# A change to a kernel

A Trainium2 kernel in raw Bass. Each change is traced through the code before it is run; then its result is given, and at the end why.

## The inputs

From the reference program:

~~~python
D_MODEL = 1024
BATCH = 1
SEQ = 512
DEPTH = 1
DEC_BATCH = 8
DEC_SEQ = 1
PAST_LEN = 2048
PAGE_SIZE = 128
HEAD_DIM = 64
N_HEADS = 8
N_KV_HEADS = 2
GROUP = N_HEADS // N_KV_HEADS
ATTN_WIDTH = N_HEADS * HEAD_DIM
KV_WIDTH = N_KV_HEADS * HEAD_DIM
POOL_WIDTH = D_MODEL - ATTN_WIDTH
POOL_WINDOWS = (2, 4, 8, 16)
POOL_GROUP = POOL_WIDTH // len(POOL_WINDOWS)
POOL_BUF = max(POOL_WINDOWS) - 1
IN_WIDTH = ATTN_WIDTH + 2 * KV_WIDTH + POOL_WIDTH
WINDOW = 128
ATTN_BLOCK = 128
N_BUCKETS = 32
MAX_EXACT = 16
REL_MAX_DIST = 128
N_EXPERTS = 32
TOP_K = 4
D_FF = D_MODEL
SWIGLU_LIMIT = 7.0
SWIGLU_ALPHA = 1.702
MOE_BLOCK = 128
EPS = 1e-6
NEG_INF = -1e30
kernel_name = "hybrid_swa_pool_moe_adaln_step"
_drawn_inputs = setup_inputs
def setup_inputs(seed: int = 0) -> dict:
    key = jax.random.key(seed)
    ks = jax.random.split(key, 26)
    def nrm(k, shape, scale):
        return jax.random.normal(k, shape, jnp.float32) * scale
    W_BUF = min(WINDOW, PAST_LEN)
    D = D_MODEL
    return {
        'x_prompt': nrm(ks[0], (BATCH, SEQ, D), 1.0),
        'x_sample': nrm(ks[1], (DEC_BATCH, DEC_SEQ, D), 1.0),
        'cache_k': nrm(ks[2], (DEPTH, DEC_BATCH, W_BUF, N_KV_HEADS, HEAD_DIM), 1.0),
        'cache_v': nrm(ks[3], (DEPTH, DEC_BATCH, W_BUF, N_KV_HEADS, HEAD_DIM), 1.0),
        'state_pool': nrm(ks[4], (DEPTH, DEC_BATCH, POOL_BUF, POOL_WIDTH), 1.0),
        'c_prompt': nrm(ks[5], (BATCH, D), 1.0),
        'c_sample': nrm(ks[6], (DEC_BATCH, D), 1.0),
        'rel_bias': nrm(ks[7], (N_BUCKETS, N_HEADS), 0.5),
        'norm_mix': 1.0 + nrm(ks[8], (DEPTH, D), 0.1),
        'w_ada': nrm(ks[9], (DEPTH, D, 6 * D), D ** -0.5),
        'b_ada': nrm(ks[10], (DEPTH, 6 * D), 0.02),
        'w_in': nrm(ks[11], (DEPTH, D, IN_WIDTH), D ** -0.5),
        'q_norm': 1.0 + nrm(ks[12], (DEPTH, HEAD_DIM), 0.1),
        'k_norm': 1.0 + nrm(ks[13], (DEPTH, HEAD_DIM), 0.1),
        'sinks': nrm(ks[14], (DEPTH, N_HEADS), 1.0),
        'w_pool': nrm(ks[15], (DEPTH, len(POOL_WINDOWS), POOL_GROUP, POOL_GROUP), POOL_GROUP ** -0.5),
        'pool_scale': 0.5 + nrm(ks[16], (DEPTH, POOL_WIDTH), 0.1),
        'w_out': nrm(ks[17], (DEPTH, D, D), D ** -0.5),
        'norm_ffn': 1.0 + nrm(ks[18], (DEPTH, D), 0.1),
        'w_router': nrm(ks[19], (DEPTH, D, N_EXPERTS), D ** -0.5),
        'b_router': nrm(ks[20], (DEPTH, N_EXPERTS), 0.01),
        'w1': nrm(ks[21], (DEPTH, N_EXPERTS, D, 2 * D_FF), D ** -0.5),
        'b1': nrm(ks[22], (DEPTH, N_EXPERTS, 2 * D_FF), 0.01),
        'w2': nrm(ks[23], (DEPTH, N_EXPERTS, D_FF, D), D_FF ** -0.5),
        'b2': nrm(ks[24], (DEPTH, N_EXPERTS, D), 0.01),
    }
def setup_inputs(seed=0):
    import zlib
    import numpy as np
    out = dict(_drawn_inputs(seed))
    spreads = {}
    factors = {'b1': 8.0, 'b2': 8.0}
    for name, (base, spread) in spreads.items():
        noise = np.random.default_rng([zlib.crc32(name.encode()), seed]).standard_normal(out[name].shape)
        drawn = base * np.exp(spread * noise) if base else spread * noise
        out[name] = __import__('jax').numpy.asarray(drawn.astype(out[name].dtype))
    for name, factor in factors.items():
        out[name] = (out[name] * factor).astype(out[name].dtype)
    return out
~~~

## The kernel

This version passes the check below. Parts that the changes do not touch are left out, as marked.

~~~python
from contextlib import ExitStack
import numpy as np
import concourse.bass as bass
from concourse import mybir
from concourse.alu_op_type import AluOpType as ALU
ACT = mybir.ActivationFunctionType
AX_X = mybir.AxisListType.X
F32, F32R, BF16, I32, U32 = (mybir.dt.float32, mybir.dt.float32r, mybir.dt.bfloat16, mybir.dt.int32,
                             mybir.dt.uint32)
P = 128
D = 1024
SEQ, NS = 512, 8
TOK = SEQ + NS
# ... lines 14 to 18 left out
NE, TOPK, DFF = 32, 4, 1024
LIMIT, ALPHA, EPS, NEG = 7.0, 1.702, 1e-6, -1e30
TP = SEQ // P
TT = TP + 1
ROWS = [P] * TP + [NS]
TURN = [0, 1, 2, TP, 3]
KC = D // P
LINE = 3 * P - 1
UNITS, W1_UNITS = 12, 8
BIAS_BUFS = 3
RING = 13
ADA_SLOTS, ADA_MORE = 3, 3
ORDER = "CCBBCBDDADDBBCCDADCBDDADCBCBCBDD"
PINNED = 2
SPLIT = "AB"
CAP = {"A": 256, "B": 128, "C": 64, "D": 32}
ROWS_PER = {"A": 1, "B": 1, "C": 2, "D": 4}
HALVES = {"A": 4, "B": 2, "C": 1, "D": 1}
RANKED = list(range(PINNED)) + sorted(range(PINNED, NE), key=lambda p: "ABCD".index(ORDER[p]))
RANK_CAP = [CAP[ORDER[p]] for p in RANKED]
EXTRAS = 24
FAR = 4096
C_KEY, C_RANK, C_NO, C_SLOT = 0, NE, 2 * NE, 3 * NE
N_ROWS = 3 * NE + 256
# ... lines 43 to 48 left out
HB = counted([HALVES[c] for c in ORDER])
SB = counted([HALVES[c] if c in SPLIT else 0 for c in ORDER])
BB = counted([2 if c == "A" else 1 for c in ORDER])
GATHERED = [16 * sum(2 if c == "A" else 1 for c in ORDER[p % 2:p + 1:2]) for p in range(NE)]
def pe_order():
    units = []
# ... lines 55 to 61 stand in the diff
EARLY = [(1, u) for u in range(1, 5)]
LOADS = [(0, u) for u in range(UNITS)] + [unit for unit in pe_order() if unit[0] and unit not in EARLY]
FREED = [unit for unit in pe_order() if unit not in EARLY]
SLOT = {unit: n for n, unit in enumerate(LOADS[:RING])}
for after, unit in zip(FREED, LOADS[RING:]):
    SLOT[unit] = SLOT[after]
ALL_USED = NE * UNITS
SPLIT_UNITS = [unit for unit in pe_order() if ORDER[unit[0]] in SPLIT]
NTH = {unit: n for n, unit in enumerate(SPLIT_UNITS)}
HI = 4
def unit_dmas(p, u):
    return 2 if u < W1_UNITS and ORDER[p] == "A" else 1
def arrivals():
    total, at = [0] * RING, {}
    for unit in LOADS:
        total[SLOT[unit]] += 16 * unit_dmas(*unit)
# ... lines 78 to 83 stand in the diff
    return o["y_prompt"][0, t * P:(t + 1) * P, :] if t < TP else o["y_sample"].rearrange("b t d -> (b t) d")
class Record:
    pass
def build(nc, i, o):
    m = Record()
    m.i, m.o = i, o
    with ExitStack() as ctx:
        def sem(name):
            return ctx.enter_context(nc.semaphore(name))
        m.sem = sem
        def dram(name, shape, dt):
            return nc.dram_tensor(name, shape, dt).ap()
        base = (nc.sbuf_base + 63) // 64 * 64
        size = {F32: 4, F32R: 4, BF16: 2, I32: 4, U32: 4}
        def at(name, shape, dt, offset):
            return nc.alloc_sbuf_tensor_at(name, shape, dt, offset=offset)
        kept = [base]
        def small(name, shape, dt=F32):
# ... lines 102 to 108 stand in the diff
        m.found = small("found", [P, NE, TT, 5], BF16)
        m.cnt = small("cnt", [P, NE])
# ... lines 111 to 138 left out
        def ot(name, shape, dt=F32):
            t = at(name, shape, dt, over[0])
            over[0] += (int(np.prod(shape[1:])) * size[dt] + 31) // 32 * 32
            assert over[0] <= kept_end
            return t
        raw0 = (kept_end + 63) // 64 * 64
        SLOT_B = 2048 * 4
# ... lines 146 to 155 left out
        m.sp = at("sp", [NS * BUF, PW], F32, s3 + 2048)
# ... lines 157 to 231 left out
        e_at = [raw0 + RING * SLOT_B]
        def et(name, shape, dt=F32):
            t = at(name, shape, dt, e_at[0])
            e_at[0] += (int(np.prod(shape[1:])) * size[dt] + 31) // 32 * 32
            return t
# ... lines 237 to 239 left out
        m.ost = et("ost", [P, D])
        m.bt = et("bt", [12, BIAS_BUFS, 512], F32R)
        e_at[0] = max(e_at[0], H0 + 45696)
        m.sel = et("sel_sb", [12, 9, P], F32R)
        m.sel_row = et("sel_row", [12, 6], F32R)
        m.rows = et("rows_sb", [P, N_ROWS])
        m.offs = et("offs_sb", [P, 3])
        assert e_at[0] <= r0
        x0 = e_at[0]
# ... lines 249 to 252 left out
        aT0 = e_at[0]
        hi0, xTl0, aTl0 = raw0 + RING * SLOT_B, x0 + 3 * KC * P * 4, aT0 + 2 * KC * P * 4
# ... lines 255 to 264 left out
        m.slot_raw = ot("slot_raw", [P, 2])
        m.slot_tok = ot("slot_tok", [P, 6, 2], I32)
        m.slot_gate = ot("slot_gate", [P, 6, 2])
# ... lines 268 to 270 left out
        m.part = ot("part", [P, NE])
# ... lines 272 to 274 left out
        m.zero_e = ot("zero_e", [P, NE])
        m.ex = ot("ex", [P, NE])
        m.base = ot("base", [P, EXTRAS])
        m.eid = ot("eid", [P, NE + EXTRAS + 1], I32)
        m.warm = ot("warm", [P, 1])
# ... lines 280 to 291 stand in the diff
        m.modd = dram("modd", [4, 9, D], F32)
        m.bd = dram("bd", [NE, 12, 512], F32R)
        m.raw_in = [sem(f"raw_in{u}") for u in range(RING)]
        m.early_in = sem("early_in")
        m.x1_out, m.x1_last = sem("x1_out"), sem("x1_last")
# ... lines 297 to 300 left out
def head(nc, m):
    i, o, bank, sem = m.i, m.o, m.bank, m.sem
# ... lines 303 to 449 left out
    def tok(t):
        return slice(t * P, t * P + ROWS[t])
# ... lines 452 to 471 left out
    with nc.Block() as block:
        @block.sync
        def _(sp):
# ... lines 475 to 479 left out
            def load_ada(n):
                c, half = n // 2, n % 2
# ... lines 482 to 559 left out
        def _(gp):
            gp.memset(m.ident[:], 0.0).then_inc(s.pad_ready, 1)
            gp.wait_ge(s.pad_ready, 1)
            gp.affine_select(out=m.ident[:], in_=m.ident[:], compare_op=ALU.not_equal, fill=1.0, base=0,
                             pattern=[[-1, P]], channel_multiplier=1).then_inc(s.ident_ready, 1)
# ... lines 565 to 610 left out
            rows = m.bd.rearrange("e (s l) c -> e s l c", l=2)
# ... lines 612 to 662 left out
            gp.affine_select(out=m.tri[:], in_=m.tri[:], compare_op=ALU.is_ge, fill=0.0, base=0,
                             pattern=[[1, P]], channel_multiplier=-1).then_inc(s.r_init, 1)
            gp.wait_ge(s.r_init, 3)
            gp.iota(m.iota_e[:], pattern=[[1, NE]], base=0, channel_multiplier=0,
                    allow_small_or_imprecise_dtypes=True).then_inc(s.r_init, 1)
            gp.wait_ge(s.r_init, 4)
            gp.iota(m.tok_no[:], pattern=[[0, TT]], base=0, channel_multiplier=1,
                    allow_small_or_imprecise_dtypes=True).then_inc(s.r_init, 1)
# ... lines 671 to 894 left out
        def _(v):
# ... lines 896 to 1113 left out
            def place():
# ... lines 1115 to 1122 left out
            def mixed(t):
# ... lines 1124 to 1132 left out
                for a in range(parts):
                    cs = slice(D // parts * a, D // parts * (a + 1))
                    out = bank[4 + 2 * (t % 2) + a][0:R, :] if t < TP else bank[3][32 * a:32 * a + R, 256:512]
                    done = v.tensor_tensor(m.h2[0:R, n % 2, cs], out, gm[0:R, cs], ALU.mult)
# ... lines 1137 to 1172 left out
        def _(pe):
# ... lines 1174 to 1182 left out
            def ada(n):
                c, half = n // 2, n % 2
# ... lines 1185 to 1296 left out
            def score(t, banks=range(4)):
# ... lines 1298 to 1300 left out
                for j in banks:
# ... lines 1302 to 1310 left out
                    half = slice(64 * odd, 64 * odd + 64)
# ... lines 1312 to 1499 left out
def experts(nc, m):
    bank, i, o = m.bank, m.i, m.o
    sem = m.sem
    unit_used, gu_free = sem("unit_used"), sem("gu_free")
    gmin_ready, silu_ready, act_ready = sem("gmin_ready"), sem("silu_ready"), sem("act_ready")
    ta_tr, a_ev, tx_tr, x_ev = sem("ta_tr"), sem("a_ev"), sem("tx_tr"), sem("x_ev")
    al_done, xl_done, mid_used, hi_done, lo_done = (sem(n) for n in ("al_done", "xl_done", "mid_used", "hi_done",
                                                                     "lo_done"))
    idx_step = sem("idx_step")
    xg_in = [sem("xg_in_even"), sem("xg_in_odd")]
    idx_ready, pc_ready = sem("idx_ready"), sem("pc_ready")
    oh_ready, i_done = sem("oh_ready"), sem("i_done")
    bias_in = [sem(f"b12_in{n}") for n in range(BIAS_BUFS)]
    bias_used, out_ev, scat_done = sem("b12_used"), sem("out_ev"), sem("scat_done")
# ... lines 1514 to 1528 stand in the diff
        extra = eng.value_load(m.eid[0:1, NE + EXTRAS:NE + EXTRAS + 1], min_val=0, max_val=EXTRAS)
        with eng.Fori(0, EXTRAS // 4) as four:
            with eng.If(four * 4 < extra):
                with eng.Fori(0, 4) as q:
                    with eng.If(four * 4 + q < extra):
# ... lines 1534 to 1550 left out
    def out_rows(p, b):
        c = ORDER[p]
        if p == NE - 1:
            return m.gu[:, 1, 0:D // ROWS_PER[c]]
        if b:
            return m.gu[:, 1:3, :].rearrange("p a n -> p (a n)")
        return m.ost[:, 0:D // ROWS_PER[c]]
# ... lines 1558 to 1564 left out
    with nc.Block() as block:
        @block.sync
        def _(sp):
            m.load_unit(sp, 1, *EARLY[1])
            sp.wait_ge(m.x1_last, 2 * 16)
# ... lines 1570 to 1572 left out
            for n in range(UNITS + 1, len(LOADS)):
# ... lines 1574 to 1576 left out
                if p >= PINNED and not u:
                    e[p] = sp.value_load(m.eid[0:1, p:p + 1], min_val=0, max_val=NE - 1)
# ... lines 1579 to 1614 stand in the diff
            def load_bias(e, buf):
                gp.dma_start(m.bt[:, buf, :], m.bd[ds(e), :, :].rearrange("e r c -> (e r) c")).then_inc(bias_in[buf], 16)
# ... lines 1617 to 1633 left out
            def gather(p):
# ... lines 1635 to 1638 left out
                if p >= 2:
                    gp.wait_ge(tx_tr, HB[p - 1])
                for b in range(blocks(ORDER[p])):
                    gp.indirect_dma_start(m.xg[p % 2][:, b, 0:D // n], None, h2d_of[n],
                                          bass.IndirectOffsetOnAxis(ap=m.slot_tok[:, p % 6, b:b + 1], axis=0),
                                          bounds_check=limit[n], oob_is_err=False).then_inc(xg_in[p % 2], 16)
            def scatter(p):
                n = ROWS_PER[ORDER[p]]
                for b in range(blocks(ORDER[p])):
                    k = BB[p] + b
                    gp.wait_ge(out_ev, k + 1)
                    if k:
                        gp.wait_ge(scat_done, 16 * k)
                    gp.indirect_dma_start(yd_of[n],
                                          bass.IndirectOffsetOnAxis(ap=m.slot_tok[:, p % 6, b:b + 1], axis=0),
                                          out_rows(p, b), None, bounds_check=limit[n], oob_is_err=False,
                                          compute_op=ALU.add).then_inc(scat_done, 16)
# ... lines 1656 to 1667 left out
                pick_static(p)
            gp.wait_ge(xg_init, 3)
# ... lines 1670 to 1679 stand in the diff
                gp.sem_inc(gathers, 1)
                load_bias(e, 0)
                gp.wait_ge(i_done, x + (NE + 1))
                gp.tensor_copy(m.bcol[:], m.base[:, ds(x)]).then_inc(pc_ready, 1)
                copy_columns(e, 0)
                gp.wait_ge(idx_ready, x + (NE + 1))
                gp.wait_ge(tx_tr, x * 2 + HB[NE])
                gp.sem_inc(gathers, 1)
# ... lines 1688 to 1705 stand in the diff
                k, n = x_place(c, g)
                to = (m.xTh if split else m.xT)[buf]
                act.wait_ge(tx_tr, before + g + 1)
                nc.scalar.copy(to[:, k:k + n, :].rearrange("p k n -> p (k n)"), bank[6][:, 0:n * P]).then_inc(x_ev, 1)
            def take_act(c, h, before, split):
                k, n = act_place(c, h)
                to = m.aTh if split else m.aT
                act.wait_ge(ta_tr, before + h + 1)
                nc.scalar.activation(to[:, k:k + n, :].rearrange("p k n -> p (k n)"), bank[7][:, 0:n * P],
                                     ACT.Copy, scale=1.0 / ALPHA).then_inc(a_ev, 1)
            def swish(c, h, before):
                gate = gate_up(c, h)[2]
                act.wait_ge(gmin_ready, before + h + 1)
                nc.scalar.activation(gate, gate, ACT.Silu, scale=ALPHA).then_inc(silu_ready, 1)
            def gated(p):
                if p < 0:
                    return
                c = ORDER[p]
# ... lines 1724 to 1730 stand in the diff
                        w = src.shape[-1]
                        done = nc.scalar.activation(out_rows(p, b)[:, n * w:(n + 1) * w], src, ACT.Copy,
                                                    scale=m.slot_gate[:, p % 6, b:b + 1])
                    done.then_inc(out_ev, 1)
            high_count = [0]
            def high_to(place):
                while high_count[0] < len(SPLIT_UNITS) and USED[SPLIT_UNITS[high_count[0]]] <= place:
                    n = high_count[0]
                    slot = SLOT[SPLIT_UNITS[n]]
                    act.wait_ge(m.raw_in[slot], ARRIVED[SPLIT_UNITS[n]])
                    for h in range(2):
                        if not n + h:
                            act.wait_ge(unit_used, USED[EARLY[-1]])
                        if n >= 2:
                            act.wait_ge(*((unit_used, USED[SPLIT_UNITS[n - 2]]) if h else (mid_used, n - 1)))
# ... lines 1746 to 1751 left out
            def last_act(p, n):
                if p >= 0:
                    c = ORDER[p]
                    h = (2 if c == "A" else 0) + n
                    if h < HALVES[c]:
                        take_act(c, h, HB[p], c in SPLIT)
# ... lines 1758 to 1760 left out
            for p in range(NE):
                c = ORDER[p]
                if c == "A":
# ... lines 1764 to 1775 left out
                    take_act(c, 1, HB[p], True)
                    high_to(USED[p, 6] + 2)
                    static_x(p + 1, 0)
                    high_to(USED[p, 7] + 2)
# ... lines 1780 to 1785 stand in the diff
                last_act(p - 1, 1)
                for g in range(4):
                    high_to(USED[p, 4 + g] + 2)
                    static_x(p + 1, g)
                for h in range(HALVES[c]):
                    swish(c, h, HB[p])
                if p:
# ... lines 1793 to 1800 stand in the diff
                for h in range(2):
                    swish("B", h, x * 2 + HB[NE])
# ... lines 1803 to 1813 stand in the diff
        def _(v):
            steps = [0]
            def step(ins):
                ins.then_inc(rank_step, 1)
# ... lines 1818 to 1821 left out
            def one_hot(p):
# ... lines 1823 to 1831 left out
                if parts == 1:
                    v.tensor_tensor(m.oh[:, :, 0:n], at.unsqueeze(2).to_broadcast([P, TT, n]),
                                    slot.unsqueeze(1).to_broadcast([P, TT, n]), ALU.is_equal).then_inc(oh_ready, 1)
                else:
                    shape = [P, TT, parts, n]
                    v.tensor_tensor(m.oh[:, :, 0:P].rearrange("p t (q n) -> p t q n", q=parts),
                                    at.unsqueeze(2).unsqueeze(3).to_broadcast(shape),
                                    slot.unsqueeze(1).unsqueeze(2).to_broadcast(shape),
                                    ALU.is_equal).then_inc(oh_ready, 1)
            def indices(p):
# ... lines 1842 to 1845 left out
                v.wait_ge(i_done, p + 2 if p else 1)
# ... lines 1847 to 1852 stand in the diff
                if count > 1:
                    v.tensor_reduce(m.slot_gate[:, buf, 0:b], found[:, :, 2:5], AX_X, ALU.add)
# ... lines 1855 to 1860 stand in the diff
                v.tensor_scalar(gate, g, LIMIT, None, ALU.min).then_inc(gmin_ready, 1)
                v.wait_ge(ta_tr, before + first)
                v.tensor_scalar(up, u, LIMIT, -LIMIT, ALU.min, ALU.max).then_inc(gu_free, 1)
            def glu(c, h, before):
                _, _, gate, up = gate_up(c, h)
                v.wait_ge(gu_free, before + h + 1)
                v.wait_ge(silu_ready, before + h + 1)
                v.scalar_tensor_tensor(up, up, 1.0, gate, ALU.add, ALU.mult).then_inc(act_ready, 1)
            def swiglu(p, first, place):
                c = ORDER[p]
                v.wait_ge(unit_used, place)
                if p >= 2 and ORDER[p - 2] == "A" and c in "AB":
                    v.wait_ge(scat_done, 16 * BB[p - 1])
                if c in SPLIT:
                    limit(c, first, HB[p], first)
                    low_to(place + 2)
                    limit(c, first + 1, HB[p], first)
                    glu(c, first, HB[p])
                    glu(c, first + 1, HB[p])
                else:
                    limit(c, 0, HB[p], 0)
                    low_to(place + 2)
                    glu(c, 0, HB[p])
            low_count = [0]
            def low_to(place):
                while low_count[0] < len(SPLIT_UNITS) and USED[SPLIT_UNITS[low_count[0]]] <= place:
                    n = low_count[0]
                    slot = SLOT[SPLIT_UNITS[n]]
                    for h in range(2):
                        half = slice(h * D, (h + 1) * D)
                        v.wait_ge(hi_done, 2 * n + h + 1)
                        v.tensor_tensor(m.rawr[slot][:, half], m.raw[:, slot, half],
                                        m.hi[:, (2 * n + h) % HI, :].bitcast(F32), ALU.subtract).then_inc(lo_done, 1)
                    low_count[0] += 1
# ... lines 1895 to 1908 left out
            def last_act(p, n):
                low_act(p, (2 if ORDER[p] == "A" else 0) + n)
# ... lines 1911 to 1963 left out
            v.tensor_reduce(m.slot_gate[:, 0, 0:1], bank[6][:, 8:11].unsqueeze(1), AX_X, ALU.add).then_inc(gates_ready, 1)
# ... lines 1965 to 1971 left out
            for p in range(NE):
                c = ORDER[p]
                if c == "A":
# ... lines 1975 to 1984 left out
                    low_to(USED[p, 4] + 2)
                    low_act(p, 0)
                    low_to(USED[p, 5] + 2)
                    low_act(p, 1)
# ... lines 1989 to 1994 stand in the diff
                indices(p + 2)
                low_to(USED[p, 3] + 1)
                last_act(p - 1, 1)
                low_to(USED[p, 4] + 1)
                for g in range(4):
                    low_to(USED[p, 4 + g] + 1)
                    low_x(p + 1, g)
                    if not g:
                        one_hot(p + 3)
# ... lines 2004 to 2035 stand in the diff
            def mm(out, lhsT, rhs, start=False, stop=False):
                return nc.tensor.matmul(out, lhsT, rhs, start=start, stop=stop, skip_group_check=True)
# ... lines 2038 to 2043 left out
            def find_slots(p):
                if p < NE:
                    pe.wait_ge(oh_ready, p + 1)
                    if p > 1:
                        pe.wait_ge(x_ev, HB[p - 1])
                        pe.wait_ge(xl_done, SB[p - 1])
                    find(ORDER[p], m.pb[:, p % 4] if p else m.found[:, 0], 5 if p else 2)
            def turn_x(c, g, xg):
# ... lines 2052 to 2055 left out
                last.then_inc(tx_tr, 1)
            def turn_rows(p, g):
                if p < NE and g < HALVES[ORDER[p]]:
# ... lines 2059 to 2061 left out
                    else:
                        pe.wait_ge(x_ev, HB[p] + g)
# ... lines 2064 to 2167 left out
            def up_static(p, u):
                if ORDER[p] in SPLIT:
                    split_unit(p, u)
                elif (p, u) in EARLY:
                    pe.wait_ge(m.early_in, len(EARLY) * 16)
                    up_unit(ORDER[p], u, m.early[p, u][:], m.xT[p % 2])
                else:
                    slot = SLOT[p, u]
                    pe.wait_ge(m.raw_in[slot], ARRIVED[p, u])
                    up_unit(ORDER[p], u, m.raw[:, slot, :], m.xT[p % 2])
            def down(p):
                c = ORDER[p]
                pe.wait_ge(a_ev, HB[p + 1])
                pe.wait_ge(al_done, SB[p + 1])
                if p:
                    pe.wait_ge(out_ev, BB[p])
                down_bias(c, m.bt[:, p % BIAS_BUFS, :])
                for u in range(W1_UNITS, UNITS):
                    if c in SPLIT:
                        split_unit(p, u)
                    else:
                        slot = SLOT[p, u]
                        pe.wait_ge(m.raw_in[slot], ARRIVED[p, u])
                        down_unit(c, u, slot)
            def turn_last_act(p, n):
                if p >= 0:
                    c = ORDER[p]
                    h = (2 if c == "A" else 0) + n
                    if h < HALVES[c]:
                        turn_act(c, h, HB[p], SB[p] + (h if c in SPLIT else 0))
# ... lines 2198 to 2210 left out
            for p in range(NE):
                c = ORDER[p]
                pe.wait_ge(bias_in[p % BIAS_BUFS], 16 * (p // BIAS_BUFS + 1))
                if p:
                    pe.wait_ge(gu_free, HB[p])
                if p >= 2 and ORDER[p - 2] == "A" and c in "AB":
                    pe.wait_ge(out_ev, BB[p - 1])
                bias = m.bt[:, p % BIAS_BUFS, :]
                up_bias(c, 0, bias)
                pe.wait_ge(x_ev, HB[p + 1])
                pe.wait_ge(xl_done, SB[p + 1])
                if c == "A":
# ... lines 2223 to 2230 left out
                    pe.wait_ge(gu_free, HB[p] + 2)
                    up_bias(c, 1, bias)
                    up_static(p, 4)
                    turn_act(c, 0, HB[p], SB[p])
                    up_static(p, 5)
                    turn_act(c, 1, HB[p], SB[p] + 1)
                    up_static(p, 6)
# ... lines 2238 to 2243 stand in the diff
                        turn_last_act(p - 1, 0)
                    if u == 3:
                        turn_last_act(p - 1, 1)
                    if u == 2:
                        find_slots(p + 2)
                    if u >= 4:
                        turn_rows(p + 1, u - 4)
# ... lines 2251 to 2259 stand in the diff
                pe.wait_ge(idx_ready, x + (NE + 1))
                pe.wait_ge(xg_in[0], x * 16 + (GATHERED[NE - 2] + 16))
                turn_x("B", 0, m.xg[0])
                pe.wait_ge(x_ev, x * 2 + (HB[NE] + 1))
                turn_x("B", 1, m.xg[0])
                pe.wait_ge(x_ev, x * 2 + (HB[NE] + 2))
                pe.wait_ge(bias_in[0], x * 16 + 16 * (-(-NE // BIAS_BUFS) + 1))
                pe.wait_ge(gu_free, x * 2 + HB[NE])
                pe.wait_ge(out_ev, x + BB[NE])
# ... lines 2269 to 2272 left out
                for h in range(2):
                    turn_act("B", h, x * 2 + HB[NE], SB[NE])
                pe.wait_ge(a_ev, x * 2 + (HB[NE] + 2))
                down_bias("B", m.bt[:, 0, :])
# ... lines 2277 to 2282 stand in the diff
        ("new_v_prompt", (1, 1, P, NKV, HD)), ("new_pool_prompt", (1, 1, BUF, PW)),
        ("new_k_sample", (1, NS, P, NKV, HD)), ("new_v_sample", (1, NS, P, NKV, HD)),
# ... lines 2285 to 2289 left out
def constants():
# ... lines 2291 to 2301 left out
    rows = np.zeros((1, N_ROWS), np.float32)
# ... lines 2303 to 2315 left out
        for half in range(2):
# ... lines 2317 to 2324 left out
def kernel(**inputs):
# ... lines 2326 to 2328 left out
    arrays, ins, outs = {}, {}, {}
    for name, a in {**inputs, **constants()}.items():
        a = np.ascontiguousarray(a)
        arrays[f"in_{name}"] = a
        ins[name] = nc.dram_tensor(f"in_{name}", a.shape, mybir.dt.from_np(a.dtype), kind="ExternalInput").ap()
    for name, shape in OUTS:
        outs[name] = nc.dram_tensor(f"out_{name}", shape, F32, kind="ExternalOutput").ap()
# ... lines 2336 to 2338 left out
~~~

## The check

Each version is built for the chip and then run in the instruction-level simulator with its race detector on. The run must end, and the outputs must be finite and agree with the reference within bounds. A version can fail by a data race, a semaphore race, a deadlock, NaN or inf, wrong values, a read of memory that it has not written, or a refusal by the build. The simulator fills memory that was never written with NaN and refuses most reads of bytes that still belong to an earlier tile.

## Change 1, to the kernel above

~~~diff
--- before.py
+++ after.py
@@ -55,7 +55,7 @@
     for p in range(NE + 1):
         up = [(p, u) for u in range(W1_UNITS)] if p < NE else []
         down = [(p - 1, u) for u in range(W1_UNITS, UNITS)] if p else []
-        cut = 4 if p < NE and ORDER[p] == "A" else W1_UNITS
+        cut = 0 if p == NE - 1 else 4 if p < NE and ORDER[p] == "A" else W1_UNITS
         units += up[:cut] + down + up[cut:]
     return units
 USED = {unit: n + 1 for n, unit in enumerate(pe_order())}
@@ -78,6 +78,10 @@
         at[unit] = total[SLOT[unit]]
     return at, total
 ARRIVED, SLOT_TOTAL = arrivals()
+LAST_A = max(p for p in range(NE) if ORDER[p] == "A")
+LAST_SPLIT = max(p for p in range(NE) if ORDER[p] in SPLIT)
+assert all(ORDER[p] in "CD" for p in range(LAST_A + 2, NE, 2)) and ORDER[-2:] == "DD" and LAST_SPLIT < NE - 2
+X_PASS = 27
 def ds(i, n=1):
     return bass.ds(i, n)
 def y_rows(o, t):
@@ -102,7 +106,8 @@
             t = at(name, shape, dt, kept[0])
             kept[0] += (int(np.prod(shape[1:])) * size[dt] + 31) // 32 * 32
             return t
-        m.bank = [ctx.enter_context(nc.psum_tensor(f"bank{b}", [P, 512], F32)) for b in range(8)]
+        m.psum = ctx.enter_context(nc.psum_tensor("banks", [P, 8, 512], F32))
+        m.bank = [m.psum[:, b, :] for b in range(8)]
         m.ident = small("ident", [P, P])
         m.eps = small("eps", [P, 1])
         m.posm = small("posm", [P, NE, TT])
@@ -280,12 +285,19 @@
         m.cmp = at("cmp", [P, NE, NE], F32, aT0)
         m.behind = at("behind", [P, EXTRAS, NE], F32, x0 + KC * P * 4)
         m.begun = at("begun", [P, EXTRAS, NE], F32, aT0 + 4096)
-        m.yf = at("yf", [P, TP, D], F32, raw0)
-        m.yfs = at("yfs", [D // NS // 2, P], F32, raw0 + TP * 4096)
-        m.xf = at("xf", [P, TP, D], F32, raw0 + RING * SLOT_B)
-        m.gf = at("gf", [P, D], F32, x0 + 3 * KC * P * 4)
-        m.xfs = at("xfs", [D // NS // 2, P], F32, x0 + 5 * KC * P * 4)
-        m.gfs = at("gfs", [D // NS // 2, P], F32, x0 + 5 * KC * P * 4 + P * 4)
+        ROW_B = D * 4
+        xg0 = hi0 + HI * ROW_B
+        m.yf = at("yf", [P, TP, D], F32, hi0)
+        m.xf = [at(f"xf{n}", [P, D], F32, place)
+                for n, place in enumerate((xg0 + ROW_B, x0 + ROW_B, xTl0, xTl0 + ROW_B))]
+        m.gf = at("gf", [P, D], F32, aT0 + ROW_B)
+        m.sample_f = at("sample_f", [P, 3 * 256], F32, aTl0 + ROW_B)
+        m.xfs, m.gfs, m.yfs = (m.sample_f[:, 256 * n:256 * n + 256] for n in range(3))
+        m.ostg = at("ostg", [P, D], F32, xTl0 + 2 * ROW_B)
+        m.g_d = at("g_d", [P, 256], F32, aTl0 + ROW_B + 3072)
+        m.of_tok = ot("of_tok", [P, TOK])
+        m.tokens = et("tokens", [P, TOK])
+        assert e_at[0] <= nc.sbuf_usable_end
         m.h2d = dram("h2d", [TOK, D], F32)
         m.yd = dram("yd", [TOK, D], F32)
         m.skew = dram("skew", [NH, P * LINE], F32)
@@ -1514,15 +1526,21 @@
     xg_init, warmed = sem("xg_init"), sem("warmed")
     eid_ready, extra_ready, rank_step, gates_ready = (sem(n) for n in ("eid_ready", "extra_ready", "rank_step",
                                                                        "gates_ready"))
-    summed, gathers, stores = sem("summed"), sem("gathers"), sem("stores")
-    gf_in, f_scaled, f_added, f_ready, f_out = (sem(n) for n in ("gf_in", "f_scaled", "f_added", "f_ready", "f_out"))
+    gathers = sem("gathers")
+    gf_in, f_step, g_step, f_added, f_ready, f_out = (sem(n) for n in ("gf_in", "f_step", "g_step", "f_added", "f_ready",
+                                                                       "f_out"))
     y_in = [sem(f"y_in{t}") for t in range(TT)]
+    tokens_ready, tok_ready, scaled, combined = (sem(n) for n in ("tokens_ready", "tok_ready", "scaled", "combined"))
+    f_zero = sem("f_zero")
     yd_of = {n: m.yd.rearrange("t (h c) -> (t h) c", h=n) if n > 1 else m.yd for n in (1, 2, 4)}
     h2d_of = {n: m.h2d.rearrange("t (h c) -> (t h) c", h=n) if n > 1 else m.h2d for n in (1, 2, 4)}
+    GF_ALL = (TP + 1 + 8) * 16
     def tok(t):
         return slice(t * P, t * P + ROWS[t])
-    def by_64(rows):
-        return rows.rearrange("t (a c) -> (t a) c", c=P)
+    def quarter(rows, q):
+        return rows[:, 256 * q:256 * q + 256]
+    def in_quarter(tile, q):
+        return tile[32 * q:32 * q + NS, :]
     def blocks(c):
         return 2 if c == "A" else 1
     def extras(eng, body):
@@ -1579,36 +1597,32 @@
                 if n >= RING:
                     sp.wait_ge(unit_used, USED[FREED[n - RING]])
                 m.load_unit(sp, e[p], p, u)
+                if (p, u) == (X_PASS, 0):
+                    sp.wait_ge(unit_used, USED[LAST_A, UNITS - 1])
+                    sp.wait_ge(m.x1_out, 3 * 16)
+                    sp.wait_ge(m.x1_last, 2 * 16)
+                    for t in range(TP):
+                        sp.dma_start(m.xf[t][:], y_rows(o, t)).then_inc(gf_in, 16)
+                    sp.dma_start(m.gf[:], m.modd[3, NS:NS + 1, :].to_broadcast([P, D])).then_inc(gf_in, 16)
+                    sp.wait_ge(f_zero, 1)
+                    for q in range(4):
+                        sp.dma_start(in_quarter(m.xfs, q), quarter(y_rows(o, TP), q)).then_inc(gf_in, 16)
+                        sp.dma_start(in_quarter(m.gfs, q), quarter(m.modd[3, 0:NS, :], q)).then_inc(gf_in, 16)
             def load_extra(x):
                 ex = sp.value_load(m.eid[0:1, ds(x + NE)], min_val=0, max_val=NE - 1)
                 for u in range(UNITS):
                     sp.wait_ge(unit_used, x * UNITS + (ALL_USED + u + 1 - UNITS))
                     m.load_unit(sp, ex, 0, u)
-            sp.wait_ge(unit_used, USED[SPLIT_UNITS[-1]])
-            sp.dma_start(m.gf[:], m.modd[3, NS:NS + 1, :].to_broadcast([P, D])).then_inc(gf_in, 16)
-            sp.dma_start(m.gfs[:], by_64(m.modd[3, 0:NS, :])).then_inc(gf_in, 16)
-            sp.wait_ge(m.x1_out, 3 * 16)
-            sp.wait_ge(m.x1_last, 2 * 16)
-            for t in range(TP):
-                sp.dma_start(m.xf[:, t, :], y_rows(o, t)).then_inc(gf_in, 16)
-            sp.dma_start(m.xfs[:], by_64(y_rows(o, TP))).then_inc(gf_in, 16)
             sp.wait_ge(extra_ready, 1)
             sp.wait_ge(unit_used, ALL_USED)
             extra = extras(sp, load_extra)
-            sp.wait_ge(unit_used, extra * UNITS + ALL_USED)
-            sp.wait_ge(summed, 1)
             for t in range(TP):
-                sp.dma_start(m.yf[:, t, :], m.yd[tok(t), :]).then_inc(y_in[t], 16)
-            sp.dma_start(m.yfs[:], by_64(m.yd[tok(TP), :])).then_inc(y_in[TP], 16)
-            for t in range(TP):
-                if t == 1:
-                    sp.wait_ge(f_added, 1)
-                else:
-                    sp.wait_ge(f_ready, max(t, 1))
-                sp.dma_start(y_rows(o, t), m.yf[:, t, :]).then_inc(f_out, 16)
-            sp.wait_ge(f_ready, TP)
-            sp.dma_start(by_64(y_rows(o, TP)), m.yfs[:]).then_inc(f_out, 16)
-            sp.wait_ge(f_out, TT * 16)
+                sp.wait_ge(f_ready, extra * TT + (t + 1))
+                sp.dma_start(y_rows(o, t), m.xf[t][:]).then_inc(f_out, 16)
+            sp.wait_ge(f_ready, extra * TT + TT)
+            for q in range(4):
+                sp.dma_start(quarter(y_rows(o, TP), q), in_quarter(m.xfs, q)).then_inc(f_out, 16)
+            sp.wait_ge(f_out, (TP + 4) * 16)
         @block.gpsimd
         def _(gp):
             limit = {n: gp.to_reg(TOK * n - 1) for n in (1, 2, 4)}
@@ -1670,10 +1684,27 @@
             for p in range(NE + 2):
                 if p:
                     bias(p + 1)
-                if p >= 2:
+                if p >= 2 and p - 2 < NE - 1:
                     scatter(p - 2)
                 pick_static(p + 4)
                 gather(p + 2)
+                if p == LAST_A + 3:
+                    gp.wait_ge(unit_used, USED[LAST_A, UNITS - 1])
+                    gp.memset(m.sample_f[:], 0.0).then_inc(f_zero, 1)
+                if p == 3:
+                    gp.iota(m.tokens[:], pattern=[[1, TOK]], base=-FAR, channel_multiplier=0,
+                            allow_small_or_imprecise_dtypes=True).then_inc(tokens_ready, 1)
+            gp.wait_ge(scat_done, 16 * BB[NE - 1])
+            for t in (TP - 1, *range(TP - 1)):
+                gp.dma_start(m.yf[:, t, :], m.yd[tok(t), :]).then_inc(y_in[t], 16)
+            gp.wait_ge(f_zero, 1)
+            for q in range(4):
+                gp.dma_start(in_quarter(m.yfs, q), quarter(m.yd[tok(TP), :], q)).then_inc(y_in[TP], 16)
+            gp.wait_ge(gf_in, GF_ALL)
+            gp.wait_ge(y_in[TP - 1], 16)
+            gp.tensor_tensor(m.yf[:, TP - 1, :], m.yf[:, TP - 1, :], m.gf[:], ALU.mult).then_inc(g_step, 1)
+            gp.wait_ge(g_step, 1)
+            gp.tensor_tensor(m.xf[TP - 1][:], m.xf[TP - 1][:], m.yf[:, TP - 1, :], ALU.add).then_inc(g_step, 1)
             def one(x):
                 e = gp.value_load(m.eid[0:1, ds(x + NE)], min_val=0, max_val=NE - 1)
                 gp.wait_ge(bias_used, x + NE)
@@ -1688,18 +1719,8 @@
                 gp.indirect_dma_start(m.xg[0][:, 0, :], None, m.h2d,
                                       bass.IndirectOffsetOnAxis(ap=m.slot_tok[:, 0, 0:1], axis=0),
                                       bounds_check=limit[1], oob_is_err=False).then_inc(xg_in[0], 16)
-                gp.wait_ge(out_ev, x + (BB[NE] + 1))
-                gp.sem_inc(stores, 1)
-                gp.indirect_dma_start(m.yd, bass.IndirectOffsetOnAxis(ap=m.slot_tok[:, 0, 0:1], axis=0),
-                                      m.ost[:], None, bounds_check=limit[1], oob_is_err=False,
-                                      compute_op=ALU.add).then_inc(scat_done, 16)
-                gp.wait_ge(scat_done, x * 16 + 16 * (BB[NE] + 1))
-            gp.wait_ge(scat_done, 16 * BB[NE])
             gp.wait_ge(extra_ready, 1)
             extras(gp, one)
-            gp.sem_inc(summed, 1)
-            gp.wait_ge(f_scaled, 2)
-            gp.tensor_tensor(m.yf[:, 1, :], m.yf[:, 1, :], m.xf[:, 1, :], ALU.add).then_inc(f_added, 1)
         @block.scalar
         def _(act):
             def take_x(c, g, buf, before, split):
@@ -1724,7 +1745,7 @@
                 act.wait_ge(unit_used, USED[p, UNITS - 1])
                 for b in range(blocks(c)):
                     k = BB[p] + b
-                    if k and not b and p < NE - 1:
+                    if k and not b:
                         act.wait_ge(scat_done, 16 * k)
                     outs = out_banks(c, b)
                     for n, src in enumerate(outs):
@@ -1780,6 +1801,11 @@
                     for h in range(2, 4):
                         swish(c, h, HB[p])
                     continue
+                if p == NE - 1:
+                    last_act(p - 1, 0)
+                    gated(p - 1)
+                    swish(c, 0, HB[p])
+                    continue
                 high_to(USED[p, 1] + 2)
                 last_act(p - 1, 0)
                 high_to(USED[p, 3] + 2)
@@ -1793,8 +1819,6 @@
                     high_to(USED[p - 1, UNITS - 1] + 2)
                     gated(p - 1)
             last_act(NE - 1, 0)
-            last_act(NE - 1, 1)
-            gated(NE - 1)
             def one(x):
                 for g in range(2):
                     take_x("B", g, 0, x * 2 + HB[NE], False)
@@ -1803,11 +1827,12 @@
                 for h in range(2):
                     take_act("B", h, x * 2 + HB[NE], False)
                 act.wait_ge(unit_used, x * UNITS + (ALL_USED + UNITS))
-                act.wait_ge(scat_done, x * 16 + 16 * BB[NE])
+                act.wait_ge(combined, x * TT + TT)
                 for n, src in enumerate(out_banks("B", 0)):
                     done = nc.scalar.activation(m.ost[:, n * 512:(n + 1) * 512], src, ACT.Copy,
                                                 scale=m.slot_gate[:, 0, 0:1])
                 done.then_inc(out_ev, 1)
+            act.wait_ge(scat_done, 16 * BB[NE - 1])
             act.wait_ge(extra_ready, 1)
             extras(act, one)
         @block.vector
@@ -1847,6 +1872,9 @@
                 if p >= 6:
                     v.wait_ge(scat_done, 16 * BB[p - 5])
                 slots(n, b, p % 6, p + 1)
+                if p == NE - 1:
+                    v.wait_ge(tokens_ready, 1)
+                    rows_of_tokens()
             def slots(n, b, buf, count):
                 found = bank[6][:, 0:5 * b].rearrange("p (b w) -> p b w", w=5)
                 v.tensor_reduce(m.slot_raw[:, 0:b], found[:, :, 0:2], AX_X, ALU.add).then_inc(idx_step, 1)
@@ -1855,6 +1883,24 @@
                 v.wait_ge(idx_step, count)
                 v.tensor_scalar(m.slot_tok[:, buf, 0:b], m.slot_raw[:, 0:b], float(n),
                                 m.offs[:, n // 2:n // 2 + 1], ALU.mult, ALU.add).then_inc(idx_ready, 1)
+            f_count = [0]
+            def f_next(ins):
+                ins.then_inc(f_step, 1)
+                f_count[0] += 1
+                v.wait_ge(f_step, f_count[0])
+            def rows_of_tokens():
+                v.tensor_scalar(m.of_tok[:], m.tokens[:], m.slot_raw[:, 0:1], None, ALU.is_equal).then_inc(tok_ready, 1)
+            def final_rows(n, t):
+                v.wait_ge(combined, n + 1)
+                if t == TP:
+                    v.tensor_tensor(m.yfs[0:96 + NS, :], m.bank[4 * (n % 2)][0:96 + NS, 0:256], m.gfs[0:96 + NS, :],
+                                    ALU.mult).then_inc(f_step, 1)
+                    v.wait_ge(f_step, f_count[0] + 1)
+                    v.tensor_tensor(m.xfs[0:96 + NS, :], m.xfs[0:96 + NS, :], m.yfs[0:96 + NS, :],
+                                    ALU.add).then_inc(f_ready, 1)
+                    return
+                rows = m.xf[t][:].rearrange("p (q c) -> p q c", c=256)
+                v.tensor_tensor(rows, rows, m.psum[:, 4 * (n % 2):4 * (n % 2) + 4, 0:256], ALU.add).then_inc(f_ready, 1)
             def limit(c, h, before, first):
                 g, u, gate, up = gate_up(c, h)
                 v.wait_ge(act_ready, before + first)
@@ -1989,6 +2035,15 @@
                     low_to(USED[p, 7] + 1)
                     swiglu(p, 2, USED[p, 7])
                     continue
+                if p == NE - 1:
+                    low_to(ALL_USED)
+                    v.wait_ge(gf_in, GF_ALL)
+                    for q in range(4):
+                        part = slice(32 * q, 32 * q + 32)
+                        copied = v.tensor_copy(m.g_d[part, :], m.gf[part, 256 * q:256 * q + 256])
+                    f_next(copied)
+                    swiglu(p, 0, USED[p, 7])
+                    continue
                 low_to(USED[p, 1] + 2)
                 last_act(p - 1, 0)
                 low_to(USED[p, 2] + 1)
@@ -2004,32 +2059,53 @@
                 swiglu(p, 0, USED[p, 7])
                 if p == ORDER.index("A") - 2:
                     extra_passes()
-            low_to(ALL_USED)
-            last_act(NE - 1, 0)
-            last_act(NE - 1, 1)
+            for t in range(TP - 1):
+                v.wait_ge(y_in[t], 16)
+                f_next(v.tensor_tensor(m.yf[:, t, :], m.yf[:, t, :], m.gf[:], ALU.mult))
+                f_next(v.tensor_tensor(m.xf[t][:], m.xf[t][:], m.yf[:, t, :], ALU.add))
+            v.wait_ge(y_in[TP], 4 * 16)
+            whole = slice(0, 96 + NS)
+            f_next(v.tensor_tensor(m.yfs[whole, :], m.yfs[whole, :], m.gfs[whole, :], ALU.mult))
+            f_next(v.tensor_tensor(m.xfs[whole, :], m.xfs[whole, :], m.yfs[whole, :], ALU.add))
+            v.wait_ge(unit_used, ALL_USED)
+            v.scalar_tensor_tensor(m.ostg[:, 0:256], bank[4][:, 0:256], m.slot_gate[:, (NE - 1) % 6, 0:1], m.g_d[:],
+                                   ALU.mult, ALU.mult).then_inc(scaled, 1)
+            v.tensor_scalar(out_rows(NE - 1, 0), bank[4][:, 0:256], m.slot_gate[:, (NE - 1) % 6, 0:1], None,
+                            ALU.mult).then_inc(out_ev, 1)
+            v.wait_ge(g_step, 2)
+            for n, t in enumerate(range(TT)):
+                final_rows(n, t)
             def one(x):
                 v.wait_ge(pc_ready, x * 3 + (2 * NE + 1))
                 v.scalar_tensor_tensor(m.oh[:, :, 0:P], m.pcol[:, 0, :].unsqueeze(2).to_broadcast([P, TT, P]), m.bcol[:, 0:1],
                                        row(C_SLOT, P).unsqueeze(1).to_broadcast([P, TT, P]), ALU.subtract,
                                        ALU.is_equal).then_inc(oh_ready, 1)
                 v.wait_ge(i_done, x + (NE + 2))
-                v.wait_ge(scat_done, x * 16 + 16 * BB[NE])
+                v.wait_ge(tx_tr, x * 2 + HB[NE])
                 slots(1, 1, 0, x + (NE + 1))
+                v.wait_ge(combined, x * TT + TT)
+                rows_of_tokens()
                 v.wait_ge(unit_used, x * UNITS + (ALL_USED + W1_UNITS))
                 for h in range(2):
                     limit("B", h, x * 2 + HB[NE], 0)
                 for h in range(2):
                     glu("B", h, x * 2 + HB[NE])
+                v.wait_ge(out_ev, x + (BB[NE] + 1))
+                v.tensor_tensor(m.ostg[:], m.ost[:], m.gf[:], ALU.mult).then_inc(scaled, 1)
+                v.wait_ge(f_ready, x * TT + TT)
+                for n, t in enumerate(range(TT)):
+                    v.wait_ge(combined, x * TT + (TT + n + 1))
+                    if t == TP:
+                        v.tensor_tensor(m.yfs[whole, :], bank[4 * (n % 2)][whole, 0:256], m.gfs[whole, :],
+                                        ALU.mult).then_inc(f_step, 1)
+                        v.wait_ge(f_step, x + (f_count[0] + 2))
+                        v.tensor_tensor(m.xfs[whole, :], m.xfs[whole, :], m.yfs[whole, :], ALU.add).then_inc(f_ready, 1)
+                        continue
+                    rows = m.xf[t][:].rearrange("p (h c) -> p h c", c=512)
+                    v.tensor_tensor(rows, rows, m.psum[:, 4 * (n % 2):4 * (n % 2) + 2, :], ALU.add).then_inc(f_ready, 1)
+            v.wait_ge(scat_done, 16 * BB[NE - 1])
             v.wait_ge(extra_ready, 1)
             extras(v, one)
-            v.wait_ge(gf_in, 16 * (2 + TT))
-            for t in range(TT):
-                y, x, g = (m.yf[:, t, :], m.xf[:, t, :], m.gf[:]) if t < TP else (m.yfs[:], m.xfs[:], m.gfs[:])
-                v.wait_ge(y_in[t], 16)
-                v.tensor_tensor(y, y, g, ALU.mult).then_inc(f_scaled, 1)
-                if t != 1:
-                    v.wait_ge(f_scaled, t + 1)
-                    v.tensor_tensor(y, y, x, ALU.add).then_inc(f_ready, 1)
         @block.tensor
         def _(pe):
             tr = nc.tensor.transpose
@@ -2238,6 +2314,12 @@
                     turn_rows(p + 1, 0)
                     up_static(p, 7)
                     continue
+                if p == NE - 1:
+                    turn_last_act(p - 1, 0)
+                    down(p - 1)
+                    for u in range(W1_UNITS):
+                        up_static(p, u)
+                    continue
                 for u in range(W1_UNITS):
                     up_static(p, u)
                     if u == 1:
@@ -2251,9 +2333,33 @@
                 if p:
                     down(p - 1)
             turn_last_act(NE - 1, 0)
-            turn_last_act(NE - 1, 1)
             down(NE - 1)
+            def combine(before, quarters):
+                for n, t in enumerate(range(TT)):
+                    b = 4 * (n % 2)
+                    if n >= 2:
+                        pe.wait_ge(f_ready, before + (n - 1))
+                    for q in range(4):
+                        part, cols = (slice(32 * q, 32 * q + 32), slice(0, 256)) if quarters else (
+                            slice(0, P), slice(256 * q, 256 * q + 256))
+                        to = m.of_tok[part, tok(t)]
+                        if t == TP:
+                            rows = out_rows(NE - 1, 0) if quarters else m.ost[:]
+                            last = mm(bank[b][32 * q:32 * q + NS, 0:256], to, rows[part, cols], start=True, stop=True)
+                        elif quarters:
+                            last = mm(bank[b + q][:, 0:256], to, m.ostg[part, cols], start=True, stop=True)
+                        elif q < 2:
+                            last = mm(bank[b + q][:], to, m.ostg[:, 512 * q:512 * q + 512], start=True, stop=True)
+                    last.then_inc(combined, 1)
+            pe.wait_ge(tok_ready, 1)
+            pe.wait_ge(gu_free, HB[NE])
+            pe.wait_ge(x_ev, HB[NE])
+            pe.wait_ge(a_ev, HB[NE])
+            pe.wait_ge(scaled, 1)
+            pe.wait_ge(out_ev, BB[NE])
+            combine(0, True)
             def one(x):
+                pe.wait_ge(f_ready, x * TT + TT)
                 pe.wait_ge(oh_ready, x + (NE + 1))
                 pe.wait_ge(x_ev, x * 2 + HB[NE])
                 find("B", m.pb[:, 0])
@@ -2277,6 +2383,10 @@
                 for u in range(W1_UNITS, UNITS):
                     pe.wait_ge(m.raw_in[u], x * 16 + (SLOT_TOTAL[u] + 16))
                     down_unit("B", u, u)
+                pe.wait_ge(tok_ready, x + 2)
+                pe.wait_ge(scaled, x + 2)
+                pe.wait_ge(out_ev, x + (BB[NE] + 1))
+                combine(x * TT + TT, False)
             pe.wait_ge(extra_ready, 1)
             extras(pe, one)
 OUTS = [("y_prompt", (1, SEQ, D)), ("y_sample", (NS, 1, D)), ("new_k_prompt", (1, 1, P, NKV, HD)),
~~~

### Trace

1. The diff, in order.
- `pe_order`: `cut` becomes 0 for p=31, which moves down(30) ahead of up(31). New `LAST_A`, `LAST_SPLIT`, `X_PASS`.
- PSUM becomes one tensor `banks` of [P,8,512], with `bank` as views.
- `yf` moves to `hi0`. `xf` is split over four places. `gf`, `sample_f`, `ostg`, `g_d`, `of_tok` and `tokens` are placed.
- Semaphores: `summed`, `stores` and `f_scaled` go. `f_step`, `g_step`, `tokens_ready`, `tok_ready`, `scaled`, `combined` and `f_zero` come.
- SP loads x and gates at (27,0) and stores from `xf` at the end.
- gpsimd: scatter(31) is dropped. New `sample_f` memset, `tokens` iota, `yd` loads and the row-3 sum.
- ACT: a short branch for p=31. Extra passes wait on `combined`.
- DVE: `rows_of_tokens`, `g_d`, the final sums, `final_rows`.
- PE: a p=31 branch, and `combine`.

2. The build asserts. By index, A sits at 8, 16, 22; B at 2, 3, 5, 11, 12, 19, 25, 27, 29; 30 and 31 are D. `LAST_A`=22, and 24, 26, 28, 30 are C, C, C, D. `LAST_SPLIT`=29 < 30. The asserts hold. Counts: HB[32]=12+18+9+11=50, HB[31]=49, BB[32]=35, BB[31]=34, BB[30]=33. PSUM is 8*2048=16 KiB, exactly full, and a matmul still writes one bank. `of_tok` and `tokens` take 2080 bytes each; the totals behind `over[0] <= kept_end` and `nc.sbuf_usable_end` rest on lines left out.

3. Can the new last-pass order deadlock? PE at p=31 waits `gu_free` 49 (DVE swiglu(30)) and `x_ev` 50 (ACT `static_x(31, g)` at p=30), then does `turn_last_act(30, 0)`. ACT at p=31 begins with `last_act(p - 1, 0)`, giving `a_ev` 49 for down(30). down(30) also waits `out_ev` 33, from gated(29) at ACT p=30. `gated(30)` waits `scat_done` 16*33, from scatter(29) at gpsimd p=31. Then swish(31), glu, and `turn_last_act(31, 0)`. down(31) waits `out_ev` 34, from gated(30). No cycle.

4. Do all high and low halves get made? ACT at p=30 runs `high_to(USED[29, UNITS-1] + 2)`, which reaches all split units. DVE at p=30 reaches two units of down(29) by `low_to(place + 2)`, and `low_to(ALL_USED)` at p=31 makes the other two. down(29) precedes everything PE does at p=31, so nothing else waits on them in reverse.

5. Does SP at (27,0) stall on something it must itself feed? It waits `unit_used` of (22,11) and `f_zero`. gpsimd gives `f_zero` in trip 25, after scatter(23) and gather(27), whose `tx_tr` HB[26] is met by the rows of pass 25 turned in pass 24. Nothing there needs a unit of pass 27, since SP runs at most 13 units ahead. gated(23) needs `high_to(USED[23,11]+2)`, units of pass 25. Closed.

6. Are the new homes free? By the offsets, `xf[0]` is block 1 of `xg[0]`, which only an A gather fills. `xf[1]` is the upper half of `xTh[0]`, `xf[2]` and `xf[3]` the even low-x area, `gf` the upper half of `aTh`. `sample_f` (3072 bytes) plus `g_d` (1024) make the upper half of `aTl`. Even passes after 22 are C or D, and B needs 8*128*4=4096 bytes, the lower halves. SP's wait on `USED[LAST_A, UNITS - 1]` covers the last A reader. The exact tiles are in lines left out, but `hi0, xTl0, aTl0` agree with this.

7. `yf` is 16384 bytes over the `hi` ring. Its DMAs follow `gp.wait_ge(scat_done, 16 * BB[NE - 1])`, value 544, which follows down(30), after the last split unit. The same wait orders reading `yd` after every accumulating scatter. `ostg` lies on the odd low-x area, last used at 29; DVE writes it after `unit_used` ALL_USED. `tokens` is written at trip 3 after scatter(1), so the early weight tiles of pass 1 are finished even if they lie there.

8. Gate loads: 4+1+8=13 DMAs on `gf_in`, and GF_ALL=(4+1+8)*16=208. All waits on it take the full count. `y_in[TP]` has four DMAs and is waited at 64. `f_out` is 8*16, equal to (4+4)*16.

9. One-hot values. `tokens` is -4096..-3577; `slot_raw` seems to hold token minus FAR and 0 in empty slots, which is how the bounds check drops them. Zero never matches. `rows_of_tokens` follows `v.wait_ge(idx_step, count)`, so the same-engine read of `slot_raw` is fenced. Pass 31 is D: partition 32q+j is quarter q of a token, matching `combine`'s slices and `g_d`'s four copies. Empty slots have finite data times zero.

10. PSUM in `combine(0, True)`. Row tiles q write different banks b+q for t<4. For the sample tile, q writes bank 0 at partitions 32q, 256 columns: distinct row tiles but distinct quadrants. The Trainium skill's PSUM page measures the row-tile error in one bank × quadrant, while quoting AWS more strictly by bank; this remains some risk. Reuse: n=2 waits `f_ready` 1, n=3 waits 2, n=4 waits 3. DVE then reads partitions 0..103 of bank 0. Rows 8..31 hold values of n=2, finite, times `gfs` zero from the memset. No unwritten read.

11. Earlier readers of the eight banks: `gu_free` 50, `x_ev` 50, `a_ev` 50, `tok_ready`, `scaled`, `out_ev` 35. `final_rows` has one PSUM input spanning four banks, which the skill's advanced page allows.

12. `out_ev` now has two incrementers. Can the DVE one stand in for ACT's 34th? DVE waits ALL_USED, and down(31) waited 34 first. gpsimd's wait for 34 precedes the `y_in` loads that DVE waited on. ACT's 36th follows `combined` 5. Ordered everywhere.

13. DVE counts: `g_d` 1, three tiles 6, sample 2, so `f_count`=9. `final_rows` waits 10 and extra x waits x+11. The counts match. Row 3 goes through gpsimd, with `g_step` 1 between its two operations, and DVE waits 2.

14. Extra passes. `of_tok` rewrite waits `combined` x*5+5; `ost` in ACT waits the same, and ACT waited `scat_done` 544. `slot_tok` rewrite waits `tx_tr` x*2+50, past the previous gather, and scatter(30) is covered by 544. PE starts with `f_ready` x*5+5. `scaled` x+2, `tok_ready` x+2, `out_ev` x+36 agree. SP stores wait extra*5+t+1, reached only in the last extra.

15. Weighing: no fault found. The riskiest new access is the sample tile's reuse of bank 0 in `combine`, closed by `pe.wait_ge(f_ready, before + (n - 1))` and the `f_zero` memset; after it come the aliased homes, closed by the wait on `USED[LAST_A, UNITS - 1]`. What is left is unseen space totals and tile layouts. The forecast is a pass.

Verdict before the run: it passes the check (chance of passing: 80 in 100).

### Result

The version passed the check.

## Why change 1 passed

A near version failed with a data race:

~~~text
PsumBankConflict: PSUM bank conflict (core 0): DVE READ(banks) and the earlier Activation READ(banks) both use PSUM bank 4, partitions 0-31, and nothing orders them: the earlier instruction is Activation instruction #652 and engine DVE is only synchronized with Activation instructions through #651.
Prior Instruction I-7639 : ACT Activation wait:S[unit_used]>=384 out=[dt.float32@gu_185_set+512:[[2048, 128], [1, 256]]] in=[dt.float32@banks_set+2048:[[4096, 128], [1, 256]], 0, dt.float32@slot_gate_199_set+2:[[12, 128], [1, 1]], 0] func=ActivationFunctionType.Copy  update:S[out_ev]++1
[cut]
~~~

From that version to this one:

~~~diff
--- before.py
+++ after.py
@@ -1746,5 +1746,5 @@
                 for b in range(blocks(c)):
                     k = BB[p] + b
-                    if k and not b and p < NE - 1:
+                    if k and not b:
                         act.wait_ge(scat_done, 16 * k)
                     outs = out_banks(c, b)
@@ -1820,6 +1820,4 @@
                     gated(p - 1)
             last_act(NE - 1, 0)
-            last_act(NE - 1, 1)
-            gated(NE - 1)
             def one(x):
                 for g in range(2):
@@ -2073,4 +2071,6 @@
             v.scalar_tensor_tensor(m.ostg[:, 0:256], bank[4][:, 0:256], m.slot_gate[:, (NE - 1) % 6, 0:1], m.g_d[:],
                                    ALU.mult, ALU.mult).then_inc(scaled, 1)
+            v.tensor_scalar(out_rows(NE - 1, 0), bank[4][:, 0:256], m.slot_gate[:, (NE - 1) % 6, 0:1], None,
+                            ALU.mult).then_inc(out_ev, 1)
             v.wait_ge(g_step, 2)
             for n, t in enumerate(range(TT)):
@@ -2091,10 +2091,6 @@
                 for h in range(2):
                     glu("B", h, x * 2 + HB[NE])
-                v.wait_ge(unit_used, x * UNITS + (ALL_USED + UNITS))
-                for n in range(2):
-                    half = slice(512 * n, 512 * n + 512)
-                    done = v.scalar_tensor_tensor(m.ostg[:, half], bank[4 + n][:], m.slot_gate[:, 0, 0:1], m.gf[:, half],
-                                                  ALU.mult, ALU.mult)
-                done.then_inc(scaled, 1)
+                v.wait_ge(out_ev, x + (BB[NE] + 1))
+                v.tensor_tensor(m.ostg[:], m.ost[:], m.gf[:], ALU.mult).then_inc(scaled, 1)
                 v.wait_ge(f_ready, x * TT + TT)
                 for n, t in enumerate(range(TT)):
~~~

The risky place is the last pass's output in bank 4, which is needed twice: gated and scaled by `m.g_d` into `m.ostg` for the prompt rows, and gated only into `out_rows(NE - 1, 0)` for the sample rows. Here DVE makes both: the `scalar_tensor_tensor` into `m.ostg`, then `v.tensor_scalar(out_rows(NE - 1, 0), bank[4][:, 0:256], ...)`. Both are on one engine, behind `v.wait_ge(unit_used, ALL_USED)`.

The near version left the second to ACT through `gated(NE - 1)`. The message shows ACT #652, waiting `unit_used` >= 384 (32*12), reading bank 4, with DVE synchronized only through #651. Both engines waited for PE, neither for the other. The PSUM page of the Trainium skill counts two reads by different engines in one bank × quadrant as a collision, and the message applies that.

Extra passes had the same shape: DVE read `bank[4 + n]` while ACT read `out_banks("B", 0)`. Now ACT alone reads the banks, and DVE waits `out_ev` at `x + (BB[NE] + 1)` and multiplies `m.ost`. The near message shows only the static pair; the extra-pass conflict is not run.

PE's first overwrite of bank 4, at n=1 of `combine(0, True)`, follows its waits on `scaled` 1 and `out_ev` 35.

The trace in hindsight. The forecast was right. Steps 11 and 12 decided it, but only partly: they order PE's reuse of the banks and the two `out_ev` incrementers, yet never ask which engines read bank 4 after down(31), the place where the near version broke. The recounts hold: HB[NE]=50, BB[NE]=35, `scat_done` 544, `gf_in` 208, `f_step` 10 and x+11. Step 2's space totals and step 6's tile homes rested on left-out lines; the pass settles that the build accepts them and that no clash was reported in this run. Step 10's doubt about sample row tiles in different quadrants of one bank is settled for the checker only; for the chip it stays open: the page measures the row-tile error only within one bank × quadrant, its clean runs on different quadrants are of two different engines, and its AWS quote is stricter.

To carry over. When a change adds a second consumer of a PSUM result, list every engine that reads that bank × quadrant and find the wait between them, reads against reads included; a shared wait on the producer does not order them.
